# Hybrid trunk: gated linear recurrence, stick-breaking attention, convolution block and MLPs

A Trainium2 kernel in Tile, and a series of changes to it. Each change is traced through the code, then its result is given.

The kernel carries 1024 tokens through two layers in two chunks of 512. The first layer combines a gated linear recurrence with stick-breaking attention, the second is a gated depthwise-convolution module, and an MLP follows each. Every `mm3` call takes its operands as high and low F32R parts and adds three products per pair into a PSUM bank. The residual and the normed activations live in 2 KiB-per-partition tiles of tag `h`, weights stream through `raw`, `wh` and `wl`, and pool `p1` serves the first mixer before `p2` serves the rest. The framework derives all semaphores from tile accesses; slot releases, `tc.issue_after` and priorities shape the order, and `steps` interleaves MLP work with the convolution.

## The inputs

The reference program's inputs, by name, type and shape:

~~~text
x: float32 [1, 1024, 1024]
ev_norm_g: float32 [1, 1024]
ev_w_in: float32 [1, 1024, 2560]
ev_conv_w: float32 [1, 4, 512]
ev_conv_b: float32 [1, 512]
ev_gate_a_w: float32 [1, 8, 64, 64]
ev_gate_a_b: float32 [1, 512]
ev_gate_x_w: float32 [1, 8, 64, 64]
ev_gate_x_b: float32 [1, 512]
ev_lam: float32 [1, 512]
ev_w_out: float32 [1, 1024, 1024]
od_norm_g: float32 [1, 1024]
od_pw1_w: float32 [1, 1024, 2048]
od_pw1_b: float32 [1, 2048]
od_dw_w: float32 [1, 31, 1024]
od_dw_b: float32 [1, 1024]
od_ln_g: float32 [1, 1024]
od_ln_b: float32 [1, 1024]
od_pw2_w: float32 [1, 1024, 1024]
od_pw2_b: float32 [1, 1024]
mlp_norm_g: float32 [2, 1024]
mlp_w1: float32 [2, 1024, 4096]
mlp_w2: float32 [2, 4096, 1024]
final_g: float32 [1024]
~~~

## The kernel

This version passes the check below.

~~~python
from contextlib import ExitStack, nullcontext
import concourse.bass as bass
import concourse.tile as tile
from concourse import mybir
from concourse.masks import make_identity
from concourse._compat import with_exitstack
F32 = mybir.dt.float32
F32R = mybir.dt.float32r
BF16 = mybir.dt.bfloat16
AF = mybir.ActivationFunctionType
ALU = mybir.AluOpType
PSUM = bass.MemoryType.PSUM
P = 128
D = 1024
S = 1024
C = 512
NCH = S // C
KT = D // P
NH = 2
TT = C // P
FF = 4096
KCONV = 31
HALO = KCONV - 1
G = 4
RMS_EPS = 1e-6
LN_EPS = 1e-5
@with_exitstack
def tile_hybrid_trunk(
    ctx: ExitStack,
    tc: tile.TileContext,
    x_in, ev_norm_g, ev_w_in, ev_conv_w, ev_conv_b, ev_gate_a_w, ev_gate_a_b,
    ev_gate_x_w, ev_gate_x_b, ev_lam, ev_w_out, od_norm_g, od_pw1_w, od_pw1_b,
    od_dw_w, od_dw_b, od_ln_g, od_ln_b, od_pw2_w, od_pw2_b, mlp_norm_g, mlp_w1,
    mlp_w2, final_g, out,
):
    nc = tc.nc
    V, A, T, Q = nc.vector, nc.scalar, nc.tensor, nc.gpsimd
    cp = ctx.enter_context(tc.tile_pool(name="cp", bufs=1))
    hp_ = ctx.enter_context(tc.tile_pool(name="hp", bufs=48))
    wp = ctx.enter_context(tc.tile_pool(name="wp", bufs=4))
    lp = ctx.enter_context(tc.tile_pool(name="lp", bufs=8))
    sp = ctx.enter_context(tc.tile_pool(name="sp", bufs=12))
    ps = ctx.enter_context(tc.tile_pool(name="ps", bufs=2, space=PSUM))
    sp.tile([P, 16], F32, tag="pad", bufs=1, name="pad_sp")
    def ht(name, dt=F32R):
        return hp_.tile([P, C], dt, tag="h", name=name)
    def hf(name):
        return ht(name, F32)
    def xt_(name, dt=F32):
        return ht(name, dt)
    def lt(name):
        return lp.tile([P, HALO + C], F32, tag="l", name=name)
    def mm_ps(name):
        return mmp[0].tile([P, C], F32, tag="mm", bufs=mmp[1], name=name)
    def m1_ps(name):
        return mmp[0].tile([P, C], F32, tag="m1", bufs=2, name=name)
    def tr_ps(name):
        return ps.tile([P, C], F32, tag="tr", bufs=2, name=name)
    ident_r = cp.tile([P, P], F32R, name="ident_r")
    ident = ident_r.bitcast(F32)
    mask = cp.tile([P, P], F32R, name="mask")
    for t_, fill in ((ident_r, None), (mask, -1e30)):
        raw_c = wp.tile([P, P], F32, tag="wl", bufs=4, name="raw_c")
        if fill is None:
            make_identity(nc, raw_c)
        else:
            Q.memset(raw_c, 0.0)
            Q.affine_select(out=raw_c, in_=raw_c, pattern=[[-1, P]], compare_op=ALU.is_gt,
                            fill=fill, base=0, channel_multiplier=1)
        V.tensor_copy(t_, raw_c)
    cp.tile([P, 16], F32, name="pad_cp")
    mhalf = cp.tile([P, 1], F32, name="mhalf")
    Q.memset(mhalf, -0.5)
    waiting, credit = [], [0.0]
    def paced(ins, n):
        credit[0] = credit[0] + n if waiting else 0.0
        while waiting and credit[0] >= 1:
            with tc.issue_after(ins.ins):
                waiting.pop(0)()
            credit[0] -= 1
    def raw_tile(name):
        return wp.tile([P, 2048], F32, tag="raw", bufs=2, name=name)
    def split_w(raw, name):
        hi = wp.tile([P, 1024], F32R, tag="wh", bufs=4, name=f"wh_{name}")
        lo = wp.tile([P, 1024], F32R, tag="wl", bufs=4, name=f"wl_{name}")
        A.copy(hi, raw)
        paced(V.tensor_tensor(lo, raw, hi.bitcast(F32), op=ALU.subtract), 1)
        return hi, lo
    def col_units(w, c0, c1, name):
        raw = raw_tile(f"raw_{name}")
        wk = w.rearrange("(k p) m -> p k m", p=P)
        if c1 == c0 + P:
            r3 = raw.rearrange("p (k m) -> p k m", k=KT)
            nc.sync.dma_start(r3, wk[:, :, c0:c0 + 2 * P])
            srcs = [r3[:, :, i * P:(i + 1) * P] for i in range(2)]
        else:
            r4 = raw.rearrange("p (i k m) -> p i k m", i=2, k=KT)
            srcs = [r4[:, i] for i in range(2)]
            for r, c in zip(srcs, (c0, c1)):
                nc.sync.dma_start(r, wk[:, :, c:c + P])
        def unit(i):
            hi = wp.tile([P, KT, P], F32R, tag="wh", bufs=4, name=f"wh_{name}{i}")
            lo = wp.tile([P, KT, P], F32R, tag="wl", bufs=4, name=f"wl_{name}{i}")
            A.copy(hi, srcs[i])
            paced(V.tensor_tensor(lo, srcs[i], hi.bitcast(F32), op=ALU.subtract), 2)
            return hi, lo
        return unit
    def row_load(w, k0, c0, name):
        raw = raw_tile(f"raw_{name}")
        ks = [k0 + i for i in range(4)] if isinstance(k0, int) else list(k0)
        i = 0
        while i < 4:
            n = 1
            while i + n < 4 and ks[i + n] == ks[i] + n:
                n += 1
            nc.sync.dma_start(raw[:, i * C:(i + n) * C].rearrange("p (k m) -> p k m", k=n),
                              w[ks[i] * P:(ks[i] + n) * P, c0:c0 + C].rearrange("(k p) m -> p k m", p=P))
            i += n
        return raw
    def row_unit(raw, i, name):
        hi, lo = split_w(raw[:, i * 1024:(i + 1) * 1024], f"{name}{i}")
        return [(hi[:, j * C:(j + 1) * C], lo[:, j * C:(j + 1) * C]) for j in range(2)]
    def row_units(w, k0, c0, name):
        raw = row_load(w, k0, c0, name)
        return row_unit(raw, 0, name) + row_unit(raw, 1, name)
    def mm3(acc, prs):
        n = len(prs)
        for i, ((lh, ll), (rh, rl)) in enumerate(prs):
            T.matmul(acc, ll, rh, start=(i == 0), stop=False)
            T.matmul(acc, lh, rl, start=False, stop=False)
            T.matmul(acc, lh, rh, start=False, stop=(i == n - 1))
    def colmm(acc, unit, hT):
        hi, lo = unit
        mm3(acc, [((hi[:, k, :], lo[:, k, :]), hT[k]) for k in range(KT)])
    def split(src, name):
        hi, lo = ht(f"{name}h"), ht(f"{name}l")
        A.copy(hi, src)
        V.tensor_tensor(lo, src, hi.bitcast(F32), op=ALU.subtract)
        return hi, lo
    def rstd_of(xt, junk, name, vector=False):
        rs = sp.tile([P, 1], F32, tag="rs", name=f"rs_{name}")
        if vector:
            st = sp.tile([P, NH, 6], F32, tag="st", name=f"nst_{name}")
            for h in range(NH):
                V.bn_stats(st[:, h, :], xt[h])
            mv = sp.tile([P, 2], F32, tag="mv", name=f"nmv_{name}")
            V.bn_aggr(mv, st)
            V.scalar_tensor_tensor(rs, mv[:, 0:1], mv[:, 0:1], mv[:, 1:2], op0=ALU.mult, op1=ALU.add)
            Q.tensor_scalar(rs, rs, RMS_EPS, None, op0=ALU.add)
        else:
            ss = sp.tile([P, 2], F32, tag="ss", name=f"ss_{name}")
            for h in range(NH):
                A.activation(junk, xt[h], AF.Square, accum_out=ss[:, h:h + 1])
            Q.tensor_tensor(rs, ss[:, 0:1], ss[:, 1:2], op=ALU.add)
            Q.tensor_scalar(rs, rs, 1.0 / D, RMS_EPS, op0=ALU.mult, op1=ALU.add)
        Q.tensor_tensor(rs, rs, mhalf, op=ALU.pow)
        return rs
    def norm(xt, g, g0, temp, name):
        res = []
        for _ in norm_parts(xt, g, g0, temp, name, TT, res):
            pass
        return res
    def norm_parts(xt, g, g0, temp, name, nt, res):
        rs = []
        for t0 in range(0, TT, nt):
            ts = slice(t0 * P, (t0 + nt) * P)
            for h in range(NH):
                xn = [temp(f"xn_{name}{h}{t}")[:, :C] for t in range(t0, t0 + nt)]
                for t in range(t0, t0 + nt):
                    if h == 0:
                        rs.append(rstd_of(xt[t], xn[t - t0], f"{name}{t}", name == "e0" and t % 2 == 1))
                    V.tensor_scalar(xn[t - t0], xt[t][h], rs[t], None, op0=ALU.mult)
                for kk in range(KT // NH):
                    k = h * (KT // NH) + kk
                    pt = tr_ps(f"nps_{name}{k}")[:, :nt * P]
                    for i in range(nt):
                        T.transpose(pt[:, i * P:(i + 1) * P], xn[i][:, kk * P:(kk + 1) * P], ident)
                    if t0 == 0:
                        res.append((ht(f"hh_{name}{k}"), ht(f"hl_{name}{k}")))
                    hi, lo = res[k]
                    gk = vec(g, g0 + k)
                    ins = A.activation(hi[:, ts], pt, AF.Identity, scale=gk)
                    ins2 = V.scalar_tensor_tensor(lo[:, ts], pt, gk, hi[:, ts].bitcast(F32), op0=ALU.mult,
                                                  op1=ALU.subtract)
                    yield ins, ins2
    def load_x(c, temp, name, ts=range(TT)):
        xt = []
        for t in ts:
            r = (c * TT + t) * P
            hs = [temp(f"{name}{c}{t}{h}") for h in range(NH)]
            for h in range(NH):
                nc.sync.dma_start(hs[h], x_in[0, r:r + P, h * C:(h + 1) * C])
            xt.append(hs)
        return xt
    def rows_into_x(acts, ws, h, xt, name):
        for t in range(TT):
            acc = mm_ps(f"o_{name}{t}")
            mm3(acc, [((a[0][:, t * P:(t + 1) * P], a[1][:, t * P:(t + 1) * P]), w)
                      for a, w in zip(acts, ws)])
            paced(V.tensor_tensor(xt[t][h], acc, xt[t][h], op=ALU.add), 1.5)
    def mlp(layer, hT, xt, name):
        acts, units = {}, {}
        def m1(f):
            if f % 2 == 0:
                units[f] = units[f + 1] = col_units(mlp_w1[layer], f * P, (f + 1) * P, f"w1{name}{f}")
            acc = m1_ps(f"m1_{name}{f}")
            colmm(acc, units[f](f % 2), hT)
            r = bt(f"r_{name}{f}")
            A.activation(r, acc, AF.Relu)
            hi, lo = bt(f"ah_{name}{f}", F32R), bt(f"al_{name}{f}", F32R)
            A.activation(hi, r, AF.Square)
            A.activation(r, r, AF.Square)
            paced(V.tensor_tensor(lo, r, hi.bitcast(F32), op=ALU.subtract), 2.5)
            acts[f] = (hi, lo)
        def m2(g, h):
            ws = row_units(mlp_w2[layer], g * G, h * C, f"w2{name}{g}{h}")
            rows_into_x([acts[g * G + i] for i in range(G)], ws, h, xt, f"{name}{g}{h}")
        NF = FF // P
        order = [(m1, f) for f in range(G)]
        for g in range(NG):
            n = (g + 1) * G
            order += [(m1, n)] if n < NF else []
            order += [(m2, g, 0), (m2, g, 1)]
            order += [(m1, f) for f in range(n + 1, min(n + G, NF))]
        return [(i, lambda s=s: s[0](*s[1:])) for i, s in enumerate(order)]
    NG = FF // (G * P)
    w_in = ev_w_in[0]
    y = [[None] * KT for _ in range(NCH)]
    dp = ctx.enter_context(tc.tile_pool(name="dp", bufs=1, space=bass.MemoryType.DRAM))
    with tc.tile_pool(name="p1", bufs=1) as p1, tc.tile_pool(name="ps1", bufs=1, space=PSUM) as ps1:
        mmp = (ps1, 2)
        def qt(name):
            return p1.tile([P, C], F32R, tag="q", bufs=8, name=name)
        def rt(name):
            return p1.tile([P, C], F32, tag="r", bufs=4, name=name)
        def at(name):
            return p1.tile([P, C + 16], F32, tag="a", bufs=6, name=name)
        def yt(name):
            return p1.tile([P, C], F32, tag="r", bufs=4, name=name)
        vecs = {}
        def load_vecs(groups, dma, name):
            rows = [(nm, ap.rearrange("a (k p) -> (a k) p", p=P)) for nm, ap in groups]
            nrow = sum(r.shape[0] for _, r in rows)
            t = cp.tile([P, nrow], F32, name=f"vec{name}")
            raw, off = lt(f"vraw{name}"), 0
            for nm, ap in rows:
                n = ap.shape[0]
                dma(raw[off:off + n, :P], ap)
                vecs[nm] = (t, off)
                off += n
            pt = tr_ps(f"vecps{name}")
            T.transpose(pt[:, :nrow], raw[:nrow, :P], ident[:nrow, :nrow])
            V.tensor_copy(t, pt[:, :nrow])
        def vec(nm, i):
            t, off = vecs[nm]
            return t[:, off + i:off + i + 1]
        NB = 2
        xa = load_x(0, xt_, "xa", range(NB))
        load_vecs([("ev_g", ev_norm_g)], nc.scalar.dma_start, "e")
        wraw = [row_load(w_in, 0, 2048, "v0")]
        xa += load_x(0, xt_, "xa", range(NB, TT))
        wraw.append(row_load(w_in, 4, 2048, "v1"))
        xa2 = load_x(1, xt_, "xa")
        vt, wv, hT = [], [], [[]]
        def v_cols(c, ts=range(TT)):
            for t in ts:
                acc = mm_ps(f"v{c}{t}")
                mm3(acc, [((hT[c][k][0][:, t * P:(t + 1) * P], hT[c][k][1][:, t * P:(t + 1) * P]), wv[k])
                          for k in range(KT)])
                v_ = xt_(f"vt{c}{t}")
                A.copy(v_, acc)
                vt.append(v_)
        for i, (ins, ins2) in enumerate(norm_parts(xa, "ev_g", 0, at, "e0", NB, hT[0])):
            if i < KT and i % 2 == 0:
                with ExitStack() as st:
                    if i >= KT // 2:
                        st.enter_context(tc.issue_after(ins.ins))
                        st.enter_context(tc.issue_after(ins2.ins))
                    wv.extend(row_unit(wraw[i // 4], i // 2 % 2, f"v{i // 4}"))
            if i % KT == KT - 1:
                v_cols(0, range(i // KT * NB, (i // KT + 1) * NB))
        hT.append(norm(xa2, "ev_g", 0, at, "e1"))
        v_cols(1)
        load_vecs([("conv_b", ev_conv_b), ("ga_b", ev_gate_a_b), ("gx_b", ev_gate_x_b), ("lam", ev_lam),
                   ("conv_w", ev_conv_w[0]), ("od_g", od_norm_g), ("mlp_g", mlp_norm_g),
                   ("pw1_b", od_pw1_b), ("dw_b", od_dw_b), ("ln_g", od_ln_g), ("ln_b", od_ln_b)],
                  nc.sync.dma_start, "r")
        dwT = cp.tile([P, KCONV * KT], F32, name="dwT")
        nr = KCONV * KT // 2
        dw_rows = od_dw_w[0].rearrange("t (k p) -> (t k) p", p=P)
        for h in range(2):
            draw = lt(f"draw{h}")
            nc.sync.dma_start(draw[:nr, :P], dw_rows[h * nr:(h + 1) * nr])
            pt = tr_ps("dwps")
            T.transpose(pt[:, :nr], draw[:nr, :P], ident[:nr, :nr])
            V.tensor_copy(dwT[:, h * nr:(h + 1) * nr], pt[:, :nr])
        lam = vecs["lam"][0][:, vecs["lam"][1]:vecs["lam"][1] + 4]
        lc = [cp.tile([P, 4], F32, name=f"lc{i}") for i in range(6)]
        V.tensor_scalar(lc[0], lam, -1.0, None, op0=ALU.mult)
        V.tensor_tensor(lc[0], lc[0], lam, op=ALU.min)
        V.memset(lc[1], 2.718281828459045)
        Q.tensor_tensor(lc[1], lc[1], lc[0], op=ALU.pow)
        V.tensor_scalar(lc[2], lc[1], 2.0, None, op0=ALU.add)
        V.reciprocal(lc[3], lc[2])
        V.tensor_tensor(lc[2], lc[1], lc[3], op=ALU.mult)
        V.tensor_tensor(lc[3], lc[2], lc[2], op=ALU.mult)
        V.tensor_scalar(lc[4], lc[3], 1.0 / 17.0, None, op0=ALU.mult)
        for d in (15.0, 13.0, 11.0, 9.0, 7.0, 5.0, 3.0):
            V.scalar_tensor_tensor(lc[4], lc[4], 1.0 / d, lc[3], op0=ALU.add, op1=ALU.mult)
        V.scalar_tensor_tensor(lc[4], lc[4], 1.0, lc[2], op0=ALU.add, op1=ALU.mult)
        V.tensor_scalar(lc[5], lam, 0.0, 4.0, op0=ALU.min, op1=ALU.mult)
        c4 = cp.tile([P, 4], F32, name="c4")
        V.scalar_tensor_tensor(c4, lc[4], -8.0, lc[5], op0=ALU.mult, op1=ALU.add)
        gaw, gxw = [p1.tile([P, 4, P], F32, name=n) for n in ("gaw", "gxw")]
        for gw, src in ((gaw, ev_gate_a_w), (gxw, ev_gate_x_w)):
            Q.memset(gw, 0.0)
            s4 = src[0].rearrange("(c h) i j -> h i c j", h=2)
            for h in range(2):
                nc.sync.dma_start(gw[h * 64:(h + 1) * 64, :, h * 64:(h + 1) * 64], s4[h])
        last = [None] * 4
        LAST = (3, 7)
        SETS = ((0, 1, 2, 4), (3, 5, 6, 7))
        def keep(c, k, t):
            y[c][k] = t
            if k not in LAST:
                y[c][k] = dp.tile([P, C], F32, name=f"yd{c}{k}")
                nc.sync.dma_start(y[c][k], t)
        def lru(m, xr, gt):
            xc = [lt(f"xc{m}{c}")[:, :C] for c in range(NCH)]
            nt, ig = [None] * NCH, [None] * NCH
            def decay(c):
                A.activation(xc[c], xr[c][:, 3:3 + C], AF.Identity, bias=vec("conv_b", m),
                             scale=vec("conv_w", 12 + m))
                for k in range(3):
                    V.scalar_tensor_tensor(xc[c], xr[c][:, k:k + C], vec("conv_w", 4 * k + m), xc[c],
                                           op0=ALU.mult, op1=ALU.add)
                pr = tr_ps(f"pr{m}{c}")
                T.matmul(pr, gaw[:, m, :], xc[c], start=True, stop=True)
                nt[c] = rt(f"nt{m}{c}")
                A.activation(nt[c], pr, AF.Sigmoid, bias=vec("ga_b", m))
                A.activation(nt[c], nt[c], AF.Tanh, scale=c4[:, m:m + 1])
                return A.activation(nt[c], nt[c], AF.Relu, scale=-1.0)
            def gate(c):
                pi = tr_ps(f"pi{m}{c}")
                T.matmul(pi, gxw[:, m, :], xc[c], start=True, stop=True)
                ig[c] = rt(f"ig{m}{c}")
                A.activation(ig[c], pi, AF.Sigmoid, bias=vec("gx_b", m))
                V.tensor_tensor(ig[c], ig[c], xc[c], op=ALU.mult)
            def gelu(c):
                gl = xc[c]
                A.activation(gl, gt[c], AF.Square, scale=0.044715 ** 0.5)
                V.scalar_tensor_tensor(gl, gl, 1.0, gt[c], op0=ALU.add, op1=ALU.mult)
                A.activation(gl, gl, AF.Tanh, scale=0.7978845608028654)
                V.scalar_tensor_tensor(gt[c], gl, 1.0, gt[c], op0=ALU.add, op1=ALU.mult)
            def scan(c):
                sq = xr[c][:, :C]
                A.activation(nt[c], nt[c], AF.Identity, bias=1.0)
                rc = xc[c]
                for b in range(4):
                    V.reciprocal(rc[:, b * P:(b + 1) * P], nt[c][:, b * P:(b + 1) * P])
                A.activation(nt[c], rc, AF.Identity, bias=-1.0, scale=2.0)
                V.scalar_tensor_tensor(sq, rc, 2.0, sq, op0=ALU.mult, op1=ALU.mult)
                V.tensor_tensor(ig[c], ig[c], sq, op=ALU.mult)
                hh = rc
                V.tensor_tensor_scan(hh, nt[c], ig[c], 0.0 if c == 0 else last[m], op0=ALU.mult, op1=ALU.add)
                if c < NCH - 1:
                    last[m] = sp.tile([P, 1], F32, tag=f"lh{m}", bufs=1, name=f"lh{m}{c}")
                    Q.tensor_copy(last[m], hh[:, C - 1:C])
                V.scalar_tensor_tensor(gt[c], gt[c], 0.5, hh, op0=ALU.mult, op1=ALU.mult)
                keep(c, m, gt[c])
            with tc.high_priority(offset=140):
                decay(0)
                gate(0)
                ins = decay(1)
            with tc.issue_after(ins.ins):
                for c in range(NCH):
                    A.activation(xr[c][:, :C], nt[c], AF.Sqrt)
            gelu(0)
            scan(0)
            gate(1)
            gelu(1)
            scan(1)
        def lru_cols(m):
            u = col_units(w_in, 512 + m * P, m * P, f"xg{m}")
            xr, gt = [], []
            for i in range(2):
                un = u(i)
                for c in range(NCH):
                    acc = mm_ps(f"xg{i}{m}{c}")
                    colmm(acc, un, hT[c])
                    t_ = lt(f"xgt{i}{m}{c}")
                    if i == 0:
                        A.copy(t_[:, 3:3 + C], acc)
                        if c == 0:
                            Q.memset(t_[:, 0:3], 0.0)
                        else:
                            Q.tensor_copy(t_[:, 0:3], xr[0][:, C:C + 3])
                        xr.append(t_)
                    else:
                        A.copy(t_[:, :C], acc)
                        gt.append(t_[:, :C])
            lru(m, xr, gt)
        def attention(c, hp, q1, q2, ks):
            av = ps1.tile([P, C], F32, tag="av", bufs=1, name=f"av{hp}{c}")
            order = None
            for tt in range(TT):
                n = (c * TT + tt + 1) * P
                carry = [None, None]
                hi_s = n
                while hi_s > 0:
                    lo_s = (hi_s - 1) // C * C
                    w = hi_s - lo_s
                    nb = w // P
                    diag = hi_s == n
                    wts = []
                    for j in range(2):
                        nm = f"{c}{hp}{tt}{j}{lo_s}"
                        z = ps1.tile([P, C], F32, tag="z", bufs=3, name=f"z{nm}")
                        ts_, k_ = slice(tt * P, (tt + 1) * P), ks[lo_s // C][j]
                        with tc.high_priority(offset=1000):
                            T.matmul(z[:, :w], q1[j][:, ts_], k_[:, :w], start=True, stop=False)
                            T.matmul(z[:, :w], q2[j][:, ts_], k_[:, :w], start=False, stop=not diag)
                            if diag:
                                T.matmul(z[:, w - P:w], ident_r, mask, start=False, stop=True)
                        ke = at(f"ke{nm}")
                        with tc.high_priority(offset=1000):
                            A.activation(ke[:, :w], z[:, :w], AF.Sigmoid, scale=-0.125)
                            A.activation(z[:, :w], z[:, :w], AF.Sigmoid, scale=0.125)
                        ini = 1.0 if diag else carry[j]
                        if diag:
                            Q.memset(ke[:, w:w + 1], 1.0)
                        else:
                            Q.tensor_copy(ke[:, w:w + 1], ini)
                        V.tensor_tensor_scan(ke[:, :w][:, ::-1], ke[:, :w][:, ::-1], ke[:, :w][:, ::-1],
                                             ini, op0=ALU.mult, op1=ALU.bypass)
                        if lo_s > 0:
                            carry[j] = sp.tile([P, 1], F32, tag="carry", bufs=6, name=f"ca{nm}")
                            V.tensor_copy(carry[j], ke[:, 0:1])
                        V.tensor_tensor(ke[:, :w], z[:, :w], ke[:, 1:w + 1], op=ALU.mult)
                        pt = tr_ps(f"wt{nm}")
                        with tc.high_priority(offset=1000):
                            for b in range(nb):
                                T.transpose(pt[:, b * P:(b + 1) * P], ke[:, b * P:(b + 1) * P], ident)
                        A.copy(ke[:, :w], pt[:, :w])
                        wts.append(ke)
                    with tc.issue_after(order) if order is not None else nullcontext(), tc.high_priority(offset=2000):
                        for b in range(nb):
                            for j in (1, 0):
                                hc = (2 * hp + j) * 64
                                ins = T.matmul(av[j * 64:j * 64 + 64, tt * P:(tt + 1) * P],
                                               vt[lo_s // P + b][:, hc:hc + 64], wts[j][:, b * P:(b + 1) * P],
                                               start=(diag and b == 0), stop=(lo_s == 0 and b == nb - 1))
                    order = ins.ins
                    hi_s = lo_s
            ys = yt(f"yt{hp}{c}")
            V.tensor_copy(ys, av)
            keep(c, 4 + hp, ys)
        def qk_cols(hp):
            u = col_units(w_in, 1024 + hp * P, 1536 + hp * P, f"qk{hp}")
            half = [slice(0, 64), slice(64, 128)]
            q1, q2, ks = [[], []], [], [[], []]
            un = u(0)
            for c in range(NCH):
                acc = mm_ps(f"q{hp}{c}")
                colmm(acc, un, hT[c])
                q1[c] = [qt(f"q1{hp}{c}{j}") for j in range(2)]
                q2.append([qt(f"q2{hp}{c}{j}") for j in range(2)])
                for j in range(2):
                    a, b = half[j], half[1 - j]
                    Q.memset(q2[c][j][b].bitcast(F32), 0.0)
                    A.copy(q1[c][j][a], acc[a])
                    A.copy(q1[c][j][b], acc[a])
                    V.tensor_tensor(q2[c][j][a], acc[a], q1[c][j][a].bitcast(F32), op=ALU.subtract)
            un = u(1)
            for c in range(NCH):
                acc = mm_ps(f"k{hp}{c}")
                colmm(acc, un, hT[c])
                ks[c] = [xt_(f"ks{hp}{c}{j}", F32R) for j in range(2)]
                for j in range(2):
                    a, b = half[j], half[1 - j]
                    A.copy(ks[c][j][a], acc[a])
                    V.tensor_tensor(ks[c][j][b], acc[a], ks[c][j][a].bitcast(F32), op=ALU.subtract)
            for c in range(NCH):
                attention(c, hp, q1[c], q2[c], ks)
        for i in range(4):
            lru_cols(i)
            qk_cols(i)
        def out_proj(cs, i, h):
            ws = row_units(ev_w_out[0], SETS[i], h * C, f"wo{cs[0]}{i}{h}")
            for c in cs:
                rows_into_x([y[c][k] for k in SETS[i]], ws, h, x[c], f"wo{h}{c}")
        def split_y(i):
            for k in SETS[i]:
                for c in range(NCH):
                    if k not in LAST:
                        t_ = hf(f"yr{c}{k}")
                        nc.sync.dma_start(t_, y[c][k])
                        y[c][k] = t_
            for k in SETS[i]:
                for c in range(NCH):
                    y[c][k] = split(y[c][k], f"y{c}{k}")
        split_y(0)
        x = [load_x(c, xt_, "xr") for c in range(NCH)]
        for h in range(NH):
            out_proj((0, 1), 0, h)
        split_y(1)
        for h in range(NH):
            out_proj((0,), 1, h)
        hm = [norm(x[0], "mlp_g", 0, at, "m0")]
        for h in range(NH):
            out_proj((1,), 1, h)
    p2 = ctx.enter_context(tc.tile_pool(name="p2", bufs=1))
    p2.tile([P, 96], F32, tag="pad", bufs=1, name="pad_p2")
    ps2 = ctx.enter_context(tc.tile_pool(name="ps2", bufs=1, space=PSUM))
    mmp = (ps2, 4)
    def bt(name, dt=F32):
        return p2.tile([P, C], dt, tag="b", bufs=11, name=name)
    def ct(name):
        return p2.tile([P, C], F32, tag="c", bufs=9, name=name)
    halo = cp.tile([P, KT, HALO], F32, name="halo")
    def pw1(c, h1, u, cv, mps):
        w = od_pw1_w[0]
        for mp in mps:
            un = [col_units(w, D + m * P, m * P, f"pw{c}{m}") for m in (2 * mp, 2 * mp + 1)]
            for i in range(2):
                m = mp * 2 + i
                n = f"{c}{m}"
                acc = m1_ps(f"pg{n}")
                colmm(acc, un[i](0), h1)
                sg = bt(f"sg{n}")
                A.activation(sg, acc, AF.Sigmoid, bias=vec("pw1_b", KT + m))
                acc = m1_ps(f"pv{n}")
                colmm(acc, un[i](1), h1)
                t_ = lt(f"u{n}")
                ins = V.scalar_tensor_tensor(t_[:, HALO:], acc, vec("pw1_b", m), sg, op0=ALU.add, op1=ALU.mult)
                if c == 0:
                    Q.memset(t_[:, :HALO], 0.0)
                else:
                    V.tensor_copy(t_[:, :HALO], halo[:, m, :])
                if c < NCH - 1:
                    V.tensor_copy(halo[:, m, :], t_[:, C:])
                u.append(t_)
                paced(ins, 7)
            conv(c, (2 * mp, 2 * mp + 1), u, cv)
    def conv(c, ms, u, cv):
        for m in ms:
            o = ct(f"cv{c}{m}")
            A.activation(o, u[m][:, HALO:], AF.Identity, bias=vec("dw_b", m),
                         scale=dwT[:, HALO * KT + m:HALO * KT + m + 1])
            cv.append(o)
        for k in range(HALO):
            for m in ms:
                waiting.append(lambda k=k, m=m: V.scalar_tensor_tensor(
                    cv[m], u[m][:, k:k + C], dwT[:, k * KT + m:k * KT + m + 1], cv[m],
                    op0=ALU.mult, op1=ALU.add))
    def layer_norm(c, cv, s):
        xh = []
        def normed(t):
            st = sp.tile([P, NH, 6], F32, tag="st", name=f"st{c}{t}")
            pts = []
            for h in range(NH):
                pt = tr_ps(f"lt{c}{t}{h}")
                for kk in range(4):
                    T.transpose(pt[:, kk * P:(kk + 1) * P], cv[h * 4 + kk][:, t * P:(t + 1) * P], ident)
                V.bn_stats(st[:, h, :], pt)
                pts.append(pt)
            mv = sp.tile([P, 2], F32, tag="mv", name=f"mv{c}{t}")
            V.bn_aggr(mv, st)
            rs = sp.tile([P, 1], F32, tag="rs", name=f"lr{c}{t}")
            Q.tensor_scalar(rs, mv[:, 1:2], LN_EPS, None, op0=ALU.add)
            Q.tensor_tensor(rs, rs, mhalf, op=ALU.pow)
            nb = sp.tile([P, 1], F32, tag="nb", name=f"nb{c}{t}")
            V.scalar_tensor_tensor(nb, mv[:, 0:1], -1.0, rs, op0=ALU.mult, op1=ALU.mult)
            hs = []
            for h in range(NH):
                o = lt(f"xh{c}{t}{h}")[:, :C]
                A.activation(o, pts[h], AF.Identity, bias=nb, scale=rs)
                hs.append(o)
            xh.append(hs)
        def back(m):
            h, kk = divmod(m, 4)
            pt = tr_ps(f"lb{c}{m}")
            for t in range(TT):
                T.transpose(pt[:, t * P:(t + 1) * P], xh[t][h][:, kk * P:(kk + 1) * P], ident)
            sg = ct(f"ls{c}{m}")
            A.activation(sg, pt, AF.Sigmoid, bias=vec("ln_b", m), scale=vec("ln_g", m))
            v_ = ct(f"lv{c}{m}")
            A.activation(v_, pt, AF.Identity, bias=vec("ln_b", m), scale=vec("ln_g", m))
            V.tensor_tensor(v_, v_, sg, op=ALU.mult)
            s.append(split(v_, f"s{c}{m}"))
        return [lambda t=t: normed(t) for t in range(TT)] + [lambda m=m: back(m) for m in range(KT)]
    def pw2_bias(c):
        for h in range(NH):
            bb = ct(f"pw2b{c}{h}")
            nc.sync.dma_start(bb, od_pw2_b[:, h * C:(h + 1) * C].to_broadcast((P, C)))
            for t in range(TT):
                Q.tensor_tensor(x[c][t][h], x[c][t][h], bb, op=ALU.add)
    def pw2(c, s, kg, h):
        ws = row_units(od_pw2_w[0], kg * 4, h * C, f"q2{c}{kg}{h}")
        rows_into_x(s[kg * 4:kg * 4 + 4], ws, h, x[c], f"q2{c}{kg}{h}")
    def finish(c):
        fg = [ct(f"fg{c}{h}") for h in range(NH)]
        for h in range(NH):
            nc.sync.dma_start(fg[h], final_g[h * C:(h + 1) * C].rearrange("(a d) -> a d", a=1).to_broadcast((P, C)))
        for t in range(TT):
            o = [ct(f"fo{c}{t}{h}") for h in range(NH)]
            rs = rstd_of(x[c][t], o[0], f"f{c}{t}")
            r = (c * TT + t) * P
            for h in range(NH):
                V.scalar_tensor_tensor(o[h], x[c][t][h], rs, fg[h], op0=ALU.mult, op1=ALU.mult)
                nc.sync.dma_start(out[0, r:r + P, h * C:(h + 1) * C], o[h])
    def steps(todo, n=None, between=()):
        between = list(between)
        while between and waiting:
            waiting.pop(0)()
        n = 1000 if n is None else 1 if n < 0 else 7 + n * (G + 2)
        while todo and todo[0][0] <= n:
            todo.pop(0)[1]()
            if between:
                between.pop(0)()
        for st in between:
            st()
    hm.append(None)
    a0 = mlp(0, hm[0], x[0], "a0")
    steps(a0, -1)
    hm[1] = norm(x[1], "mlp_g", 0, ct, "m1")
    steps(a0)
    b0 = mlp(0, hm[1], x[1], "b0")
    steps(b0, -1)
    h1a = norm(x[0], "od_g", 0, ct, "oa")
    pw2_bias(0)
    steps(b0, 0)
    ua, ub, ca, cb, sa, sb = [], [], [], [], [], []
    pw1(0, h1a, ua, ca, range(KT // 2))
    steps(b0, 5)
    steps(b0, None, layer_norm(0, ca, sa))
    pw2(0, sa, 0, 0)
    h1b = norm(x[1], "od_g", 0, ct, "ob")
    pw2(0, sa, 0, 1)
    pw2(0, sa, 1, 0)
    pw2(0, sa, 1, 1)
    pw1(1, h1b, ub, cb, [0])
    h2a = norm(x[0], "mlp_g", KT, ct, "ma")
    pw2_bias(1)
    pw1(1, h1b, ub, cb, range(1, KT // 2))
    a1 = mlp(1, h2a, x[0], "a1")
    steps(a1, 4)
    steps(a1, 6, layer_norm(1, cb, sb))
    for kg in range(2):
        for h in range(NH):
            pw2(1, sb, kg, h)
    h2b = norm(x[1], "mlp_g", KT, ct, "mb")
    steps(a1)
    finish(0)
    b1 = mlp(1, h2b, x[1], "b1")
    steps(b1)
    finish(1)
_INS = ["x", "ev_norm_g", "ev_w_in", "ev_conv_w", "ev_conv_b", "ev_gate_a_w", "ev_gate_a_b",
        "ev_gate_x_w", "ev_gate_x_b", "ev_lam", "ev_w_out", "od_norm_g", "od_pw1_w", "od_pw1_b",
        "od_dw_w", "od_dw_b", "od_ln_g", "od_ln_b", "od_pw2_w", "od_pw2_b", "mlp_norm_g",
        "mlp_w1", "mlp_w2", "final_g"]
_OUTS = [((1, 1024, 1024), "float32")]
def kernel(**inputs):
    import numpy as _np
    import concourse.bacc as _bacc
    import concourse.tile as _tile
    from concourse import mybir as _mybir
    from concourse.bass_utils import run_bass_kernel_spmd as _run
    nc = _bacc.Bacc("TRN2", target_bir_lowering=False, num_devices=1)
    arrays, args = {}, []
    for name in _INS:
        a = _np.ascontiguousarray(inputs[name])
        arrays[f"in_{name}_dram"] = a
        args.append(nc.dram_tensor(f"in_{name}_dram", a.shape, _mybir.dt.from_np(a.dtype), kind="ExternalInput").ap())
    for i, (shape, dtype) in enumerate(_OUTS):
        dt = _mybir.dt.from_np(_np.dtype(dtype))
        args.append(nc.dram_tensor(f"out_{i}_dram", shape, dt, kind="ExternalOutput").ap())
    with _tile.TileContext(nc, schedule_with_timeline_sim=True) as tc:
        tile_hybrid_trunk(tc, *args)
    r = _run(nc, [arrays], core_ids=[0])
    got = tuple(r.results[0][f"out_{i}_dram"] for i in range(len(_OUTS)))
    return got[0]
~~~

## The check

Each version is built for the chip and then run in the instruction-level simulator with its race detector on. The run must end, and the outputs must be finite and agree with the reference within bounds. A version can fail by a data race (a PSUM bank conflict among them), a semaphore race, a deadlock, NaN or inf, wrong values, a read of memory that it has not written, or a refusal by the build. The simulator fills memory that was never written with NaN and refuses most reads of bytes that still belong to an earlier tile. Tile gives a tile its slot at its first write; tiles of one tag take their slots in the order in which the code first writes them, while other ready work may be reordered; a deadlock over slots is found when the kernel is built.

## Change 1, to the kernel above

~~~diff
--- before.py
+++ after.py
@@ -443,9 +443,9 @@
                                 T.transpose(pt[:, b * P:(b + 1) * P], ke[:, b * P:(b + 1) * P], ident)
                         A.copy(ke[:, :w], pt[:, :w])
                         wts.append(ke)
-                    with tc.issue_after(order) if order is not None else nullcontext(), tc.high_priority(offset=2000):
+                    with tc.issue_after(order) if order is not None else nullcontext():
                         for b in range(nb):
-                            for j in (1, 0):
+                            for j in range(2):
                                 hc = (2 * hp + j) * 64
                                 ins = T.matmul(av[j * 64:j * 64 + 64, tt * P:(tt + 1) * P],
                                                vt[lo_s // P + b][:, hc:hc + 64], wts[j][:, b * P:(b + 1) * P],
~~~

The attention's `av` matmuls lose their `tc.high_priority(offset=2000)` block and now run head `j` 0 before 1 inside each `b`. Two things are to be checked: whether every `start=True` matmul into `av` comes after the earlier `tt` groups on the same partitions have finished accumulating, and whether the `ke`, `z` and `tr` slots still free in an order that lets the `av` matmuls proceed.

`av` is `[P, C]` F32, 2 KiB per partition, so one PSUM bank. Head 0 writes partitions 0-63 and head 1 writes 64-127. `start=(diag and b == 0)` fires once per head and `tt`; the Trainium skill's page "PSUM — Partial Sum Buffer" says such a matmul clears the written-bits of the whole bank on the quadrants it writes, and that matmuls complete in program order. Dependencies are kept per bank of a tile, so the `av` matmuls stay in traced order, and `tc.issue_after(order)` ties each block behind the last matmul of the block before. A head's `tt - 1` group is therefore complete before its next start. Swapping `j` leaves each head's `b` order alone.

A block takes two `ke` tiles out of six. `z` is freed by the `V.tensor_tensor` that reads it, and `tr` by `A.copy(ke[:, :w], pt[:, :w])`; neither needs `av`. A block's matmuls wait for its own `wts`, `vt`, `order`, and the preceding attention's `V.tensor_copy(ys, av)`. All of these stand earlier in the code. Priority only ranks ready work, so no wait points forward and no circle forms.

Verdict: it passes the check.

Result: the version passed the check.

## Change 2, to the kernel above

~~~diff
--- before.py
+++ after.py
@@ -230,13 +230,13 @@
     with tc.tile_pool(name="p1", bufs=1) as p1, tc.tile_pool(name="ps1", bufs=1, space=PSUM) as ps1:
         mmp = (ps1, 2)
         def qt(name):
-            return p1.tile([P, C], F32R, tag="q", bufs=8, name=name)
+            return p1.tile([P, C], F32R, tag="q", bufs=7, name=name)
         def rt(name):
-            return p1.tile([P, C], F32, tag="r", bufs=4, name=name)
+            return p1.tile([P, C], F32, tag="r", bufs=3, name=name)
         def at(name):
-            return p1.tile([P, C + 16], F32, tag="a", bufs=6, name=name)
+            return p1.tile([P, C + 8], F32, tag="a", bufs=6, name=name)
         def yt(name):
-            return p1.tile([P, C], F32, tag="r", bufs=4, name=name)
+            return p1.tile([P, C], F32, tag="y", bufs=2, name=name)
         vecs = {}
         def load_vecs(groups, dma, name):
             rows = [(nm, ap.rearrange("a (k p) -> (a k) p", p=P)) for nm, ap in groups]
~~~

The `q` tag drops to seven slots and `r` to three, `at` tiles shrink to `C + 8` columns, and `yt` gets its own tag `y` with two slots. Two things are to be checked: whether the eighth `q` tile of a `qk_cols` call can get a slot without `attention(0, ...)` depending on it, and whether `ig[1]` in `lru` can get an `r` slot once `scan(0)` has run.

In `qk_cols` the first writes to `q` run `q2[c][j]`, `q1[c][j]` for each `c` and `j`, so the eighth is `q1[1][1]`. While it waits, the query `acc` of chunk 1 keeps one of two `mm` slots; the other passes through the key `acc` of chunk 0 and then chunk 1. `attention(0, ...)` reads `q1[0]`, `q2[0]` and, since `lo_s` is 0, only `ks[0]`. It finishes without the eighth tile and frees four `q` slots.

The `r` tag is first written as `nt[0]`, `ig[0]`, `nt[1]`, `ig[1]`. Both `Sqrt` activations read the first and third, which have slots. `scan(0)` reads `nt[0]` and `ig[0]`, last in `V.tensor_tensor_scan`, and never `ig[1]`; two of three slots then free up for `gate(1)`.

Tag `y` ends holding only `y[0][7]` and `y[1][7]`, the earlier ones having been stored by `keep`. `ke` reaches column 512 of 520. `p1` goes from 41,344 to 41,152 bytes per partition, so it fits.

Verdict: it passes the check.

Result: the version passed the check.

## Change 3, on top of change 2

~~~diff
--- before.py
+++ after.py
@@ -36,12 +36,11 @@
     nc = tc.nc
     V, A, T, Q = nc.vector, nc.scalar, nc.tensor, nc.gpsimd
     cp = ctx.enter_context(tc.tile_pool(name="cp", bufs=1))
-    hp_ = ctx.enter_context(tc.tile_pool(name="hp", bufs=48))
+    hp_ = ctx.enter_context(tc.tile_pool(name="hp", bufs=47))
     wp = ctx.enter_context(tc.tile_pool(name="wp", bufs=4))
     lp = ctx.enter_context(tc.tile_pool(name="lp", bufs=8))
     sp = ctx.enter_context(tc.tile_pool(name="sp", bufs=12))
     ps = ctx.enter_context(tc.tile_pool(name="ps", bufs=2, space=PSUM))
-    sp.tile([P, 16], F32, tag="pad", bufs=1, name="pad_sp")
     def ht(name, dt=F32R):
         return hp_.tile([P, C], dt, tag="h", name=name)
     def hf(name):
@@ -56,19 +55,14 @@
         return mmp[0].tile([P, C], F32, tag="m1", bufs=2, name=name)
     def tr_ps(name):
         return ps.tile([P, C], F32, tag="tr", bufs=2, name=name)
-    ident_r = cp.tile([P, P], F32R, name="ident_r")
-    ident = ident_r.bitcast(F32)
-    mask = cp.tile([P, P], F32R, name="mask")
-    for t_, fill in ((ident_r, None), (mask, -1e30)):
-        raw_c = wp.tile([P, P], F32, tag="wl", bufs=4, name="raw_c")
-        if fill is None:
-            make_identity(nc, raw_c)
-        else:
-            Q.memset(raw_c, 0.0)
-            Q.affine_select(out=raw_c, in_=raw_c, pattern=[[-1, P]], compare_op=ALU.is_gt,
-                            fill=fill, base=0, channel_multiplier=1)
-        V.tensor_copy(t_, raw_c)
-    cp.tile([P, 16], F32, name="pad_cp")
+    ident = cp.tile([P, P], F32, name="ident")
+    make_identity(nc, ident)
+    ident_b = cp.tile([P, P], BF16, name="ident_b")
+    make_identity(nc, ident_b)
+    mask = cp.tile([P, P], BF16, name="mask")
+    Q.memset(mask, 0.0)
+    Q.affine_select(out=mask, in_=mask, pattern=[[-1, P]], compare_op=ALU.is_gt,
+                    fill=-1e30, base=0, channel_multiplier=1)
     mhalf = cp.tile([P, 1], F32, name="mhalf")
     Q.memset(mhalf, -0.5)
     waiting, credit = [], [0.0]
@@ -230,7 +224,7 @@
     with tc.tile_pool(name="p1", bufs=1) as p1, tc.tile_pool(name="ps1", bufs=1, space=PSUM) as ps1:
         mmp = (ps1, 2)
         def qt(name):
-            return p1.tile([P, C], F32R, tag="q", bufs=7, name=name)
+            return p1.tile([P, C], F32R, tag="q", bufs=8, name=name)
         def rt(name):
             return p1.tile([P, C], F32, tag="r", bufs=3, name=name)
         def at(name):
@@ -421,7 +415,7 @@
                             T.matmul(z[:, :w], q1[j][:, ts_], k_[:, :w], start=True, stop=False)
                             T.matmul(z[:, :w], q2[j][:, ts_], k_[:, :w], start=False, stop=not diag)
                             if diag:
-                                T.matmul(z[:, w - P:w], ident_r, mask, start=False, stop=True)
+                                T.matmul(z[:, w - P:w], ident_b, mask, start=False, stop=True)
                         ke = at(f"ke{nm}")
                         with tc.high_priority(offset=1000):
                             A.activation(ke[:, :w], z[:, :w], AF.Sigmoid, scale=-0.125)
@@ -443,9 +437,9 @@
                                 T.transpose(pt[:, b * P:(b + 1) * P], ke[:, b * P:(b + 1) * P], ident)
                         A.copy(ke[:, :w], pt[:, :w])
                         wts.append(ke)
-                    with tc.issue_after(order) if order is not None else nullcontext(), tc.high_priority(offset=2000):
+                    with tc.issue_after(order) if order is not None else nullcontext():
                         for b in range(nb):
-                            for j in (1, 0):
+                            for j in range(2):
                                 hc = (2 * hp + j) * 64
                                 ins = T.matmul(av[j * 64:j * 64 + 64, tt * P:(tt + 1) * P],
                                                vt[lo_s // P + b][:, hc:hc + 64], wts[j][:, b * P:(b + 1) * P],
@@ -510,7 +504,6 @@
         for h in range(NH):
             out_proj((1,), 1, h)
     p2 = ctx.enter_context(tc.tile_pool(name="p2", bufs=1))
-    p2.tile([P, 96], F32, tag="pad", bufs=1, name="pad_p2")
     ps2 = ctx.enter_context(tc.tile_pool(name="ps2", bufs=1, space=PSUM))
     mmp = (ps2, 4)
     def bt(name, dt=F32):
~~~

Tag `h` drops to 47 slots, `q` returns to eight, the pads go, `ident` is built directly, the mask matmul becomes BF16, and the `av` matmuls change order and priority. Two things are to be checked: whether `x`, `hm[1]` and `h1a` can get their `h` slots before `b0`'s later steps run, and whether the BF16 `ident_b` and `mask` product accumulates correctly into `z`.

`x` holds 2 × 4 × 2 = 16 `h` tiles until `finish`. `hm[1]` is eight hi/lo pairs, 16 tiles, read by every `m1` step of `b0`. `norm(x[0], "od_g", 0, ct, "oa")` makes 16 more, so 48 tiles meet 47 slots. First writes follow the code, which leaves the `lo` tile of `k` = 7 without a slot until `hm[1]` is released.

`steps(b0, -1)` and `steps(b0, 0)` cover entries 0 to 7, which include `m1` for `f` 0 to 5. The other 26 stand after `pw1(0, h1a, ua, ca, range(KT // 2))`. There the accumulators of `m` = 0 read the missing `lo` tile, so they stay unfinished and hold both `m1` slots. Splits for `m` = 0 and 1 hold all four `wh` slots, and loads for `m` = 2 and 3 hold both `raw` slots. `m1(6)` needs all three tags, behind `pw1`. `hm[1]` is never released, and the circle closes.

The product of `ident_b` and `mask` is the mask itself, added with `start=False` over columns already written; that place is sound.

Verdict: it deadlocks.

Result: the version deadlocked.

~~~text
DeadlockException: Deadlock detected!
Tile hl_oa7_7131 (needed by I-7133, InstTensorScalarPtr from kernel.py::177) is waiting for a slot of tag 'h' of pool 'hp' (bufs=47); all of that tag's slots are held by hh_m10_4703, hh_m11_4712, hh_m12_4721, hh_m13_4730, hh_m14_4747, hh_m15_4756, hh_m16_4765, hh_m17_4774, hh_oa0_7059, hh_oa1_7068, hh_oa2_7077, hh_oa3_7086, hh_oa4_7103, hh_oa5_7112, hh_oa6_7121, hh_oa7_7130, hl_m10_4704, hl_m11_4713, hl_m12_4722, hl_m13_4731, hl_m14_4748, hl_m15_4757, hl_m16_4766, hl_m17_4775, hl_oa0_7060, hl_oa1_7069, hl_oa2_7078, hl_oa3_7087, hl_oa4_7104, hl_oa5_7113, hl_oa6_7122, xr000_3877, xr001_3878, xr0 [cut]
[cut]
~~~

## Change 4, on top of change 1

~~~diff
--- before.py
+++ after.py
@@ -41,7 +41,6 @@
     lp = ctx.enter_context(tc.tile_pool(name="lp", bufs=8))
     sp = ctx.enter_context(tc.tile_pool(name="sp", bufs=12))
     ps = ctx.enter_context(tc.tile_pool(name="ps", bufs=2, space=PSUM))
-    sp.tile([P, 16], F32, tag="pad", bufs=1, name="pad_sp")
     def ht(name, dt=F32R):
         return hp_.tile([P, C], dt, tag="h", name=name)
     def hf(name):
@@ -56,19 +55,14 @@
         return mmp[0].tile([P, C], F32, tag="m1", bufs=2, name=name)
     def tr_ps(name):
         return ps.tile([P, C], F32, tag="tr", bufs=2, name=name)
-    ident_r = cp.tile([P, P], F32R, name="ident_r")
-    ident = ident_r.bitcast(F32)
-    mask = cp.tile([P, P], F32R, name="mask")
-    for t_, fill in ((ident_r, None), (mask, -1e30)):
-        raw_c = wp.tile([P, P], F32, tag="wl", bufs=4, name="raw_c")
-        if fill is None:
-            make_identity(nc, raw_c)
-        else:
-            Q.memset(raw_c, 0.0)
-            Q.affine_select(out=raw_c, in_=raw_c, pattern=[[-1, P]], compare_op=ALU.is_gt,
-                            fill=fill, base=0, channel_multiplier=1)
-        V.tensor_copy(t_, raw_c)
-    cp.tile([P, 16], F32, name="pad_cp")
+    ident = cp.tile([P, P], F32, name="ident")
+    make_identity(nc, ident)
+    ident_b = cp.tile([P, P], BF16, name="ident_b")
+    make_identity(nc, ident_b)
+    mask = cp.tile([P, P], BF16, name="mask")
+    Q.memset(mask, 0.0)
+    Q.affine_select(out=mask, in_=mask, pattern=[[-1, P]], compare_op=ALU.is_gt,
+                    fill=-1e30, base=0, channel_multiplier=1)
     mhalf = cp.tile([P, 1], F32, name="mhalf")
     Q.memset(mhalf, -0.5)
     waiting, credit = [], [0.0]
@@ -234,7 +228,7 @@
         def rt(name):
             return p1.tile([P, C], F32, tag="r", bufs=4, name=name)
         def at(name):
-            return p1.tile([P, C + 16], F32, tag="a", bufs=6, name=name)
+            return p1.tile([P, C + 8], F32, tag="a", bufs=6, name=name)
         def yt(name):
             return p1.tile([P, C], F32, tag="r", bufs=4, name=name)
         vecs = {}
@@ -414,6 +408,7 @@
                     diag = hi_s == n
                     wts = []
                     for j in range(2):
+                        hs = slice(j * 64, j * 64 + 64)
                         nm = f"{c}{hp}{tt}{j}{lo_s}"
                         z = ps1.tile([P, C], F32, tag="z", bufs=3, name=f"z{nm}")
                         ts_, k_ = slice(tt * P, (tt + 1) * P), ks[lo_s // C][j]
@@ -421,7 +416,7 @@
                             T.matmul(z[:, :w], q1[j][:, ts_], k_[:, :w], start=True, stop=False)
                             T.matmul(z[:, :w], q2[j][:, ts_], k_[:, :w], start=False, stop=not diag)
                             if diag:
-                                T.matmul(z[:, w - P:w], ident_r, mask, start=False, stop=True)
+                                T.matmul(z[:, w - P:w], ident_b, mask, start=False, stop=True)
                         ke = at(f"ke{nm}")
                         with tc.high_priority(offset=1000):
                             A.activation(ke[:, :w], z[:, :w], AF.Sigmoid, scale=-0.125)
@@ -510,7 +505,6 @@
         for h in range(NH):
             out_proj((1,), 1, h)
     p2 = ctx.enter_context(tc.tile_pool(name="p2", bufs=1))
-    p2.tile([P, 96], F32, tag="pad", bufs=1, name="pad_p2")
     ps2 = ctx.enter_context(tc.tile_pool(name="ps2", bufs=1, space=PSUM))
     mmp = (ps2, 4)
     def bt(name, dt=F32):
~~~

The pad tiles go, `ident` is built directly in F32, the diagonal mask matmul uses BF16 `ident_b` and `mask`, `at` shrinks to `C + 8` columns, and an unused `hs` appears. Two things are to be checked: whether the BF16 mask product adds correctly to the F32R scores in `z`, and whether every access to `ke`, including column `w`, stays inside the narrower tile.

The two score matmuls cover `z[:, :w]`, the first with `start=True`. The mask matmul writes `z[:, w - P:w]` with `start=False`, and all three overlap, so they keep their traced order. By the Trainium skill's page "PSUM — Partial Sum Buffer", a matmul without the first flag adds where the written-bit is set, and these columns were just written. `ident_b` holds exact ones and zeros, so the product is `mask` itself, accumulated in fp32. Rounding -1e30 to BF16 leaves it finite and huge, and the two `AF.Sigmoid` calls still give 1 and 0. The F32 `ident` matches the F32 operands of `T.transpose`.

`w` is 128, 256, 384 or 512. The furthest accesses are `ke[:, w:w + 1]`, written by `Q.memset` or `Q.tensor_copy`, and `ke[:, 1:w + 1]`, both ending at column 512 of 520. `norm` takes only `[:, :C]`. Each `a` slot falls from 2112 to 2080 bytes, so `p1` shrinks, and both `rt` and `yt` declare `r` with four slots. The new `hs` is read nowhere.

Verdict: it passes the check.

Result: the version passed the check.

## Change 5, on top of change 4

~~~diff
--- before.py
+++ after.py
@@ -230,7 +230,7 @@
         def at(name):
             return p1.tile([P, C + 8], F32, tag="a", bufs=6, name=name)
         def yt(name):
-            return p1.tile([P, C], F32, tag="r", bufs=4, name=name)
+            return p1.tile([P, C], F32, tag="y", bufs=2, name=name)
         vecs = {}
         def load_vecs(groups, dma, name):
             rows = [(nm, ap.rearrange("a (k p) -> (a k) p", p=P)) for nm, ap in groups]
~~~

The `yt` tiles leave tag `r`, which keeps its four slots, for a new tag `y` with two slots of `[P, C]` F32 in pool `p1`. Two things are to be checked: whether `p1` with the added `y` slots fits in SBUF beside `cp`, `hp`, `wp`, `lp` and `sp`, and whether two `y` slots suffice for the `ys` tiles held until `split_y(1)`.

Per partition `p1` now asks for `q` 8 × 2,048 = 16,384 bytes, `r` 4 × 2,048 = 8,192, `a` 6 × 2,080 = 12,480, `y` 2 × 2,048 = 4,096, and 4,096 for `gaw` and `gxw`. That is 45,248. Five SBUF pools are already open. `hp` takes 48 × 2,048 = 98,304; `wp` takes 16,384 each for `raw`, `wh` and `wl`, 49,152 in all; `lp` takes 8 × 2,176 = 17,408, its 542 floats padded to a multiple of 32 bytes. `cp` adds 3,648, chiefly `dwT`, `halo`, `ident` and the vectors, and `sp` adds 2,624.

These sum to 171,136. The Trainium skill's page "SBUF — State Buffer" puts usable space near 208 KiB after the descriptor scratch, 212,992 bytes, which leaves at most 41,856. `p1` exceeds that by more than 3,000 bytes, so the pool cannot be placed where it is opened.

The slot count itself would do: `keep` stores the `ys` tiles of `hp` 0 to 2 to DRAM, and only `y[0][7]` and `y[1][7]` stay for `split_y(1)`. The space runs out before that matters.

Verdict: the build refuses it.

Result: the version was refused by the build.

~~~text
ValueError: Not enough space for pool "p1" with 44.1875 kb per partition, max_allocated=0 in MemoryType.SB. There was 40.71875 kb per partition left
  Pool allocated at kernel.py:224
  line 673, in kernel: tile_hybrid_trunk(tc, *args)
~~~
